# A change to a kernel

A Trainium2 kernel in raw Bass. Each change is traced through the code before it is run; then its result is given, and at the end why.

## The inputs

From the reference program:

~~~python
D_MODEL = 1024
BATCH = 1
SEQ = 256
DEPTH = 2
N_MIXERS = 2
HEAD_DIM = 64
N_HEADS = D_MODEL // HEAD_DIM
ATTN_WIDTH = N_HEADS * HEAD_DIM
ROPE_THETA = 10000.0
NORM_EPS = 1e-6
NSA_KV_HEADS = 2
NSA_GROUP = N_HEADS // NSA_KV_HEADS
NSA_KV_WIDTH = NSA_KV_HEADS * HEAD_DIM
NSA_BRANCHES = 3
CMP_LEN = 32
CMP_STRIDE = 16
CMP_HIDDEN = 256
SLC_LEN = 64
SLC_TOP = 16
WIN_LEN = 512
NSA_IN = ATTN_WIDTH + 6 * NSA_KV_WIDTH + ATTN_WIDTH + NSA_BRANCHES * N_HEADS
SLC_Q_BLOCK = 32
WIN_Q_BLOCK = 128
DIL_PATTERNS = ((128, 1), (512, 4), (2048, 16))
DIL_GROUP_HEADS = (N_HEADS - 2 * (N_HEADS // 3), N_HEADS // 3, N_HEADS // 3)
DIL_IN = 4 * ATTN_WIDTH
DIL_Q_BLOCK = 32
DEPTH_2 = 1
CONV_A_WIDTH = 512
CONV_A_K = 3
DN_HEADS = 8
DN_DK = 128
DN_DV = 128
DN_CONV_K = 5
CHUNK = 64
DN_QK = DN_HEADS * DN_DK
DN_VW = DN_HEADS * DN_DV
N_BRANCH = 2
D_FF = 2816
N_MOD = 9
EPS = 1e-6
IN_COLS = sum(SPLIT_SIZES)
SPLIT_OFFSETS = tuple(int(v) for v in np.cumsum(SPLIT_SIZES)[:-1])
def setup_inputs(seed=0):
    out = dict(first_inputs(seed))
    for name, value in second_inputs(seed + 1).items():
        if name != "x":
            out[name + "_2"] = value
    return out
def setup_inputs(seed=0):
    import zlib
    import numpy as np
    out = dict(_drawn_inputs(seed))
    spreads = {}
    factors = {'norm_g': 3.882,
     'ada_b': 3.415,
     'nsa_pe_k': 8.0,
     'nsa_pe_v': 7.076,
     'nsa_ck_w1': 3.04,
     'nsa_ck_w2': 2.987,
     'norm_ffn1_2': 5.51,
     'norm_mix_2': 2.919,
     'a_log_fwd_2': 2.958,
     'dn_norm_2': 63.535,
     'norm_ffn2_2': 21.918,
     'norm_final_2': 8.697}
    for name, (base, spread) in spreads.items():
        noise = np.random.default_rng([zlib.crc32(name.encode()), seed]).standard_normal(out[name].shape)
        drawn = base * np.exp(spread * noise) if base else spread * noise
        out[name] = jnp.asarray(drawn.astype(out[name].dtype))
    for name, factor in factors.items():
        out[name] = (out[name] * factor).astype(out[name].dtype)
    return out
~~~

## The kernel

This version passes the check below. Parts that the changes do not touch are left out, as marked.

~~~python
from contextlib import ExitStack
import numpy as np
import concourse.bass as bass
from concourse import mybir
P = 128
T = 256
TT = T // P
D = 1024
KC = D // P
NH, DH = 16, 64
G, HG = 2, 8
SCALE = DH ** -0.5
CMP_LEN, CMP_STRIDE, CMP_HIDDEN = 32, 16, 256
NCMP = (T - CMP_LEN) // CMP_STRIDE + 1
# ... lines 15 to 17 left out
DN_HEADS, DN_D = 8, 128
CONV_A = 512
EPS = 1e-6
# ... lines 21 to 26 left out
AX = mybir.AxisListType.X
CHUNKS = 2
UNIT = 512 * CHUNKS
RING = 6
SPLIT = 4
# ... lines 32 to 38 stand in the diff
    def add(name, a):
        nonlocal at
        a = np.asarray(a, np.float32).reshape(P, -1)
        parts.append(a)
        where[name] = (at, at + a.shape[1])
        at += a.shape[1]
    add("ident", np.eye(P))
    add("ones", np.ones((P, P)))
# ... lines 47 to 51 left out
    add("mask_4", np.where(causal & ((q - k) % 4 == 0), 0.0, NEG))
    add("mask_16", np.where(causal & ((q - k) % 16 == 0), 0.0, NEG))
    t = p[:, None] + P * np.arange(TT)[None, :]
    cmp_end = CMP_STRIDE * np.arange(NCMP) + CMP_LEN - 1
    add("mask_cmp", np.where(cmp_end[None, None, :] <= t[:, :, None], 0.0, NEG))
    half = DH // 2
    inv = (np.float32(10000.0) ** (-np.arange(half, dtype=np.float32) / np.float32(half))).astype(np.float32)
    ang = (t.astype(np.float32)[:, :, None] * inv[None, None, :]).astype(np.float32)
    cos, sin = np.cos(ang), np.sin(ang)
# ... lines 61 to 69 stand in the diff
    add("cum_fwd", j <= i)
    add("cum_bwd", j >= i)
    add("minus_half", np.full((P, 1), -0.5))
    add("after", j > i)
    add("before", j < i)
    add("half", np.full((P, 1), 0.5))
    return np.ascontiguousarray(np.concatenate(parts, 1)), where
CONST_TABLE, CONST_AT = constants()
class Plan:
    def __init__(self, stages):
# ... lines 80 to 86 left out
        for kind, key, lots, freers in stages:
            first = len(self.units)
# ... lines 89 to 115 left out
def column_units(w, width_cols, kc_total, kc=CHUNKS):
    lots = []
    for k0 in range(0, kc_total, kc):
        kn = min(kc, kc_total - k0)
        dmas, at = [], 0
# ... lines 121 to 131 left out
GATE_W = 416
def first_stages(A):
    both = {0: ("dve", "act"), 1: ("dve", "act")}
# ... lines 135 to 177 left out
    both = {0: ("dve", "act"), 1: ("dve", "act")}
# ... lines 179 to 217 left out
def build(nc, A, const_ap, out, last_block=2):
    ctx = ExitStack()
    with ctx:
# ... lines 221 to 225 left out
        def C(name):
            a, b = CONST_AT[name]
            return const[:, a:b]
        ident, ones = C("ident"), C("ones")
# ... lines 230 to 234 left out
        rows = sb("rows", [P, 3, P])
# ... lines 236 to 254 left out
        bank = [ctx.enter_context(nc.psum_tensor(f"bank{i}", [P, 512], F32))[:, :] for i in range(8)]
        class Space:
            def __init__(self, at=0, memory=None, end=ARENA):
                self.at, self.memory, self.end = at, arena if memory is None else memory, end
            def take(self, *shape):
                n = 1
                for s in shape:
                    n *= s
                assert self.at + n <= self.end, (self.at, n)
                view = self.memory[:, self.at:self.at + n]
                self.at += n
                names = "abcd"[:len(shape)]
                if len(shape) > 1:
                    view = view.rearrange(f"p ({' '.join(names)}) -> p {' '.join(names)}",
                                          **dict(zip(names, shape)))
                return view
# ... lines 271 to 356 left out
        def gemm(pe, stage, j, left, ready, n, kc_total=KC):
# ... lines 358 to 361 left out
            for u in units:
# ... lines 363 to 370 left out
                for tt in range(TT):
# ... lines 372 to 375 left out
                    for k in range(kn):
# ... lines 377 to 379 left out
                        mm = pe.matmul(b, x_lo, w, start=False, stop=False)
# ... lines 381 to 383 left out
                for tt in range(TT):
                    for k in range(kn):
                        x_hi, _ = left(k0 + k, tt)
                        mm = pe.matmul(bank[2 * (o % 2) + tt][:, 0:n], x_hi, lo[:, k * n:(k + 1) * n],
# ... lines 388 to 403 left out
        def turn(pe, name, b, blocks):
# ... lines 405 to 407 left out
            for src, kin, mout, col in blocks:
                mm = pe.transpose(bank[4 + i % 2][0:mout, col:col + kin], src, ident[0:kin, 0:kin])
# ... lines 410 to 416 left out
        def copy(eng, dst, src):
            return eng.tensor_copy(dst, src) if eng is nc.vector else eng.copy(dst, src)
# ... lines 419 to 455 left out
        def ada_beside(n0, i):
            n, kk = n0 + i // 8, i % 8
# ... lines 458 to 461 left out
        def ada_sum(pe, n):
# ... lines 463 to 467 left out
            if n % 6 < 4:
                for c in range(4):
                    mm = pe.matmul(bank[7][:, c:c + 1], acc[:, c * P:(c + 1) * P], ones[:, 0:1],
                                   start=True, stop=True)
            else:
                for c in range(4):
                    r = 4 * n + c
                    mm = pe.matmul(bank[6][:, c * P:(c + 1) * P], ones, acc[:, c * P:(c + 1) * P],
# ... lines 476 to 524 left out
            pool.tensor_tensor(stat[:, i, 2, :], stat[:, i, 1, :], C("minus_half").broadcast_to([P, TT]),
                               ALU.pow).then_inc(rstd_ready, 1)
# ... lines 527 to 582 left out
        def turned_left_act(act, name, banks, pair=None):
# ... lines 584 to 586 left out
        def turned_left_dve(dve, name, banks, pair=None):
# ... lines 588 to 626 left out
        blocks = nsa.take(2, CMP_LEN // 2, G, NCMP)
# ... lines 628 to 784 left out
        def nsa_dve(dve, link):
# ... lines 786 to 846 left out
            for tt in range(TT):
                mask = C("mask_cmp").rearrange("p (t n) -> p t n", t=TT)[:, tt:tt + 1, :]
                for odd in range(2):
                    half = bank[6 + odd][:, tt * HG * NCMP:(tt + 1) * HG * NCMP]
# ... lines 851 to 978 left out
        def nsa_pe(pe):
# ... lines 980 to 999 left out
            for kv in range(2):
# ... lines 1001 to 1003 left out
                for u, unit in enumerate(plan.outputs["cmp", kv][1]):
                    await_unit(pe, unit)
                    for k in range(2 * CHUNKS):
                        j = 2 * CHUNKS * u + k
                        mm = pe.matmul(bank[6 + kv][0:G * NCMP, 0:CMP_HIDDEN],
# ... lines 1009 to 1021 left out
            for g in range(G):
                for c in range(2):
                    mm = pe.matmul(bank[7][0:HG * NCMP, 256 + g * DH:256 + (g + 1) * DH],
# ... lines 1025 to 1038 left out
            for tt in range(TT):
                for h in range(NH):
                    g = h // HG
                    at = (tt * HG + h // 2) * NCMP
                    mm = pe.matmul(bank[6 + h % 2][:, at:at + NCMP],
# ... lines 1044 to 1134 left out
        def dil_act(act):
# ... lines 1136 to 1153 left out
            act.activation(lse_e, lse, ACT.Exp).then_inc(lse_exp, 1)
# ... lines 1155 to 1231 left out
        mix = Space(0)
        qkT = mix.take(2 * DN_HEADS, T)
        under_z = Space(mix.at)
        z_gain = mix.take(TT, D)
# ... lines 1236 to 1241 stand in the diff
        a_rate = mix.take(2 * DN_HEADS)
        dn_gain = mix.take(P)
        g_in = mix.take(TT, 2 * DN_HEADS)
        g_cum = mix.take(TT, 2 * DN_HEADS)
        g_off = mix.take(2 * DN_HEADS)
        g_rows = mix.take(T)
        qk_sum = mix.take(2, TT, DN_HEADS)
        k_len = mix.take(TT, DN_HEADS)
        q_scale = mix.take(TT, DN_HEADS)
        y_ss, y_ms, y_r = [mix.take(DN_HEADS, TT) for _ in range(3)]
# ... lines 1252 to 1268 left out
        v_hat = xn.rearrange("p t (h d) -> p t h d", h=DN_HEADS)
        y_b = qkT[:, 0:DN_HEADS, :].rearrange("p h (t d) -> p t h d", t=TT)
# ... lines 1271 to 1302 left out
        def copy_padded(who, b):
            if turn_reader("qkv", b) == who:
# ... lines 1305 to 1308 left out
                copy(eng, padded_out(b), turn_bank("qkv", b).rearrange("p (h t) -> p h t", h=2)).then_inc(turn_read[who], 1)
        def mix_dve(dve, link):
# ... lines 1311 to 1356 left out
            dve.wait_ge(qk_sum_read, 1)
            link(dve.reciprocal(beta_k[:, :, 0:8], qk_sum[:, 1, :, :]))
            o = plan.outputs["ba", 0][0]
            for tt in range(TT):
# ... lines 1361 to 1366 stand in the diff
                    dve.tensor_copy(pad_a[:, 2 * b:2 * b + 2, 1:T + 1],
                                    turn_bank("prod", b).rearrange("p (h t) -> p h t", h=2)).then_inc(turn_read["dve"], 1)
            await_turns_read(dve, "prod", range(2))
            for tap in range(3):
# ... lines 1371 to 1422 left out
        def read_rows(who):
            if turn_reader("grow") == who:
                await_turn(ENG[who], "grow")
                copy(ENG[who], g_rows[0:16, :], turn_bank("grow")[0:16, 0:T]).then_inc(turn_read[who], 1)
        def mix_act(act):
            act.wait_ge(rows_in, 16 * 5)
            act.activation(a_rate, head_row[:, 0:16], ACT.Exp).then_inc(rate_ready, 1)
            act.wait_ge(pads_ready, 1)
            stream_end["act"] = plan.outputs["a_out", 1][1][-1]
            for b in range(12):
                if b % 2 == 0:
                    for tt in range(TT):
# ... lines 1435 to 1437 left out
                        act.copy(tok[:, (b // 2) % 2, tt, :], gemm_bank("qkv", b // 2, tt)[:, :]).then_inc(
# ... lines 1439 to 1451 left out
            for tt in range(TT):
                await_output(act, "ca", 0, tt)
                act.copy(ca_b[:, tt, :], gemm_bank("ca", 0, tt)[:, :]).then_inc(bank_free["act", tt], 1)
            act.wait_ge(sp_ready, 1)
            act.activation(sp_e, sp_abs, ACT.Exp, scale=-1.0).then_inc(sp_exp, 1)
            act.wait_ge(sp_sum, 1)
            act.activation(sp_l, sp_u, ACT.Ln).then_inc(sp_ln, 1)
            for tt in range(TT):
                await_output(act, "ca", 1, tt)
                act.copy(ca_c[:, tt, :], gemm_bank("ca", 1, tt)[:, :]).then_inc(bank_free["act", tt], 1)
            stream_ahead("act", "ca", 2)
            for p in range(8):
# ... lines 1464 to 1466 left out
                act.activation(sq[:, p % 2, :, :], qkT[:, 2 * p:2 * p + 2, :], ACT.Square).then_inc(sq_ready, 1)
# ... lines 1468 to 1472 left out
            for tt in range(TT):
                await_output(act, "z", 0, tt)
                act.activation(z_gain[:, tt, 0:512], gemm_bank("z", 0, tt)[:, :], ACT.Silu).then_inc(bank_free["act", tt], 1)
# ... lines 1476 to 1480 left out
            for tt in range(TT):
                await_output(act, "z", 1, tt)
                act.activation(z_gain[:, tt, 512:1024], gemm_bank("z", 1, tt)[:, :], ACT.Silu).then_inc(bank_free["act", tt], 1)
            sig_all = sig.rearrange("p t g d -> p t (g d)")
            for j in range(4):
                at = GATE_W * (j + 1) - 32
# ... lines 1487 to 1492 left out
            act.wait_ge(d["y"], 2 * DN_HEADS)
# ... lines 1494 to 1503 left out
        def mix_pool(pool):
# ... lines 1505 to 1509 left out
            pool.tensor_tensor(k_len.rearrange("p t h -> p (t h)"), qk_sum[:, 1, :, :].rearrange("p t h -> p (t h)"),
                               C("half").broadcast_to([P, n]), ALU.pow).then_inc(k_len_ready, 1)
            pool.wait_ge(k_len_ready, 2)
            pool.tensor_tensor(qs, qs, C("minus_half").broadcast_to([P, n]), ALU.pow).then_inc(k_len_ready, 1)
# ... lines 1514 to 1527 left out
        def mix_pe(pe):
# ... lines 1529 to 1550 left out
            pe.matmul(bank[6][:, 40:48], C("before"), g_log[:, 1, 8:16], start=True, stop=True).then_inc(g_summed, 1)
            for p in range(8):
                pe.wait_ge(sq_ready, p + 1)
                for h in range(2):
                    c = 2 * p + h
                    for tt in range(TT):
                        col = (c // 8) * 16 + tt * 8 + c % 8
                        mm = pe.matmul(bank[7][:, col:col + 1], sq[:, p % 2, h, tt * P:(tt + 1) * P], ones[:, 0:1],
                                       start=True, stop=True)
                mm.then_inc(qk_summed_pair, 1)
# ... lines 1561 to 1586 left out
            turn_tokens(pe, "y_b", lambda tt, c: y_b[:, tt, c, :], range(4))
            for j in range(2):
                gemm(pe, "b_out", j, from_lhs, "y_b", 512)
            for b in range(4):
                pe.wait_ge(merged_ready, 2 if b < 2 else 4)
                turn_tokens(pe, "merged", lambda tt, c: sig[:, tt, 0, c * P:(c + 1) * P], [b])
# ... lines 1593 to 1624 stand in the diff
                    pe.wait_ge(bank_free[e, tt], plan.free_count(e, tt, plan.outputs["a_out", 1][0]))
# ... lines 1626 to 1838 stand in the diff
            norm_left_dve(dve, 2)
            ffn_dve(dve, "ffn1", 2, range(18, 24))
            norm_dve(dve, 3, link)
            norm_left_dve(dve, 3)
# ... lines 1843 to 1910 left out
        def _(act):
            at = 0
            for ap, n in param_rows(A):
                act.dma_start(rows[at:at + n, 0, :], ap).then_inc(params_in, 16)
                at += n
            act.dma_start(rows[0:120, 1, :], A["conv_dn_2"][0].rearrange("k (r c) -> (k r) c", c=P)).then_inc(params_in, 16)
            act.dma_start(rows[0:24, 2, :], A["ada_b"][0].rearrange("(r c) -> r c", c=P)).then_inc(params_in, 16)
            act.dma_start(rows[24:48, 2, :], A["ada_b"][1].rearrange("(r c) -> r c", c=P)).then_inc(params_in, 16)
            act.dma_start(rows[48:120, 2, :], A["b_ada_2"][0].rearrange("(r c) -> r c", c=P)).then_inc(params_in, 16)
# ... lines 1920 to 2026 left out
~~~

## The check

Each version is built for the chip and then run in the instruction-level simulator with its race detector on. The run must end, and the outputs must be finite and agree with the reference within bounds. A version can fail by a data race, a semaphore race, a deadlock, NaN or inf, wrong values, a read of memory that it has not written, or a refusal by the build. The simulator fills memory that was never written with NaN and refuses most reads of bytes that still belong to an earlier tile.

## Change 1, to the kernel above

~~~diff
--- before.py
+++ after.py
@@ -32,7 +32,8 @@
 POOL_STAGES = ("dil", "ffn1_up", "qkv", "ba", "ca")
 SUMS = 4
 DIL_MASK = ((0, 6, "window"), (6, 11, 4), (11, 16, 16))
-N_LEVELS = 7
+N_LEVELS = 6
+HALF = P // 2
 def constants():
     p = np.arange(P)
     parts, where, at = [], {}, 0
@@ -61,9 +62,11 @@
     add("rope_cos", np.concatenate([cos, cos], -1))
     add("rope_sin", np.concatenate([-sin, sin], -1))
     add("head_block", np.where(p[:, None] // NCMP == np.arange(HG)[None, :], 1.0, 0.0))
+    row, col = p[:, None] % HALF, np.arange(HALF)[None, :]
+    add("ident_half", row == col)
     for lv in range(N_LEVELS):
         s = 1 << lv
-        add(f"level_{lv}", (p[:, None] // (2 * s) == p[None, :] // (2 * s)) & (p[:, None] // s != p[None, :] // s))
+        add(f"level_{lv}", (row // (2 * s) == col // (2 * s)) & (row // s != col // s))
     j, i = p[:, None], p[None, :]
     add("incl_fwd", np.where(j <= i, 0.0, NEG))
     add("incl_bwd", np.where(j >= i, 0.0, NEG))
@@ -1236,6 +1239,7 @@
         sig = mix.take(TT, 2, D)
         beta = mix.take(TT, 2 * DN_HEADS)
         beta_k = mix.take(TT, 2 * DN_HEADS)
+        beta_near, beta_far = mix.take(TT, DN_HEADS), mix.take(TT, DN_HEADS)
         g_log = mix.take(TT, 2 * DN_HEADS)
         sp_x, sp_abs, sp_e, sp_u, sp_l = [mix.take(TT, 2 * DN_HEADS) for _ in range(5)]
         head_row = mix.take(4 * DN_HEADS)
@@ -1361,6 +1365,11 @@
                 dve.wait_ge(bank_free["act", tt], plan.free_count("act", tt, o))
             link(dve.tensor_tensor(beta_k[:, :, 8:16], beta_k[:, :, 0:8], beta[:, :, 8:16], ALU.mult))
             link(dve.tensor_tensor(beta_k[:, :, 0:8], beta_k[:, :, 0:8], beta[:, :, 0:8], ALU.mult))
+            for tt in range(TT):
+                near, far = slice(8 * tt, 8 * tt + 8), slice(8 - 8 * tt, 16 - 8 * tt)
+                dve.tensor_copy(beta_near[:, tt, :], beta_k[:, tt, near])
+                ins = dve.tensor_copy(beta_far[:, tt, :], beta_k[:, tt, far])
+            link(ins)
             for b in range(2):
                 if turn_reader("prod", b) == "dve":
                     await_turn(dve, "prod", b)
@@ -1593,32 +1602,53 @@
             for j in range(2):
                 gemm(pe, "mix_out", j, from_lhs, "merged", 512)
         LV = N_LEVELS - 1
-        FAR = (2, 2)
+        ROUNDS = DN_HEADS // 4
+        ORDER = ((0, 0), (1, 0), (0, 1), (1, 1))
+        TOP, BOTTOM = slice(0, HALF), slice(HALF, P)
         class Lane:
             def __init__(self, n, space):
                 self.bank = bank[4 * n:4 * n + 4]
-                self.shifted = space.take(2, TT, P)
-                self.decay = space.take(2, 3, P)
-                self.mix = space.take(2, 3, P)
-                self.far = space.take(2, P)
-                self.coupling = space.take(2 * TT, P)
-                self.level = space.take(2, 2 * TT, P)
-                self.X = space.take(2 * TT, P)
-                self.Y = space.take(2 * TT, P)
-                self.LX = space.take(2 * TT, P)
-                self.u = space.take(2 * TT, P)
-                self.rhs = self.shifted
-                self.o = space.take(TT, P)
+                at = space.at
+                self.decay = space.take(2, 2, 3, P)
+                under = Space(at, space.memory, space.at)
+                self.u_near, self.u_far = under.take(2, TT, P), under.take(2, TT, P)
+                self.mix = space.take(2, 2, 3, P)
+                self.far = space.take(2, 2, P)
+                at = space.at
+                self.coupling = space.take(2, 2 * TT, P)
+                under = Space(at, space.memory, space.at)
+                self.rhs, self.o = under.take(2, TT, P), under.take(2, TT, P)
+                self.blocks = space.take(8, HALF)
+                at = space.at
+                self.level = space.take(2, 8, HALF)
+                self.inverse = Space(at, space.memory, space.at).take(2, 2 * TT, P)
+                self.X, self.Y = space.take(8, HALF), space.take(8, HALF)
+                self.LX = space.take(8, HALF)
+                self.LX6 = self.LX[:, 0:2 * TT, :]
         lanes = [Lane(0, Space(0, lane_mem[:, :], 2 * SPLIT * UNIT)), Lane(1, Space(mix.at))]
-        PAIRS = DN_HEADS // 2
-        d_names = ["products", "shifted", "decay", "system", "first", "first_turned", "first_x", "lx", "lx_copied",
-                   "stepped", "updated", "z_near", "u_near", "w", "rhs", "z_far", "u_far", "o", "o_scaled", "squared",
-                   "mean", "rms", "y", "level"]
+        d_names = ["rows", "shifted", "decay", "products", "system", "mixed", "blocks", "level", "first", "first_turned",
+                   "first_x", "lx", "lx_copied", "x_stepped", "y_stepped", "x_updated", "y_updated", "lx6", "lx6_copied",
+                   "corner", "inverse", "z_near", "u_near", "w", "rhs", "z_far", "u_far", "o", "o_scaled",
+                   "squared", "mean", "rms", "y"]
         d = {n: sem("delta_" + n) for n in d_names}
-        def at_level(h, s):
-            return (h // 2) * 2 * LV + 2 * (s - 1) + h % 2 + 1
-        def masked_level(h, s):
-            return (h // 2) * 2 * (LV + 1) + 2 * s + h % 2 + 1
+        def head(r, n, a=0):
+            return 4 * r + 2 * n + a
+        def at_head(r, n, a):
+            return 4 * r + 2 * a + n + 1
+        def at_lane(r, n):
+            return 2 * r + n + 1
+        def at_level(r, n, s):
+            return 2 * LV * r + 2 * (s - 1) + n + 1
+        def masked_level(r, n, s):
+            return 2 * (LV + 1) * r + 2 * s + n + 1
+        def rows_bank(L, a):
+            return L.bank[3 - a]
+        def in_halves(pe, out, left, right):
+            for m in range(8):
+                for half in (TOP, BOTTOM):
+                    mm = pe.matmul(out[half, m * HALF:(m + 1) * HALF], left[half, m, :], right(half, m),
+                                   start=True, stop=True)
+            return mm
         def delta_pe(pe):
             for tt in range(TT):
                 for e in ("dve", "act"):
@@ -1626,213 +1656,268 @@
             await_turns_read(pe, "grow", [0])
             await_turns_read(pe, "v", range(4))
             pe.wait_ge(mod_ready, 30)
-            for pair in range(PAIRS):
-                heads = (2 * pair, 2 * pair + 1)
-                for h in heads:
-                    b = lanes[h % 2].bank
-                    if pair:
-                        pe.wait_ge(d["o_scaled"], h - 1)
+            for r in range(ROUNDS):
+                for n, a in ORDER:
+                    L = lanes[n]
+                    if r and a == 0:
+                        pe.wait_ge(d["o_scaled"], at_lane(r - 1, n))
                     for dr in range(2):
-                        c = dr * DN_HEADS + h
-                        pe.matmul(b[3][:, dr * T:(dr + 1) * T], ident[0:16, c:c + 1].broadcast_to([16, P]),
-                                  g_rows[0:16, :], start=True, stop=True)
+                        c = dr * DN_HEADS + head(r, n, a)
+                        mm = pe.matmul(rows_bank(L, a)[:, dr * T:(dr + 1) * T], ident[0:16, c:c + 1].broadcast_to([16, P]),
+                                       g_rows[0:16, :], start=True, stop=True)
+                    mm.then_inc(d["rows"], 1)
+                for n, a in ORDER:
+                    L, h = lanes[n], head(r, n, a)
                     kT, qT = qkT[:, DN_HEADS + h, :], qkT[:, h, :]
-                    for i, (jt, it) in enumerate(((0, 0), (1, 1), (0, 1), (1, 0))):
-                        pe.matmul(b[0][:, i * P:(i + 1) * P], kT[:, jt * P:(jt + 1) * P], kT[:, it * P:(it + 1) * P],
+                    pairs = ((0, 0), (1, 1), (0, 1), (1, 0))
+                    if a:
+                        pe.wait_ge(d["system"], at_head(r, n, 0))
+                    for i, (jt, it) in enumerate(pairs):
+                        pe.matmul(L.bank[0][:, i * P:(i + 1) * P], kT[:, jt * P:(jt + 1) * P], kT[:, it * P:(it + 1) * P],
                                   start=True, stop=True)
-                        mm = pe.matmul(b[1][:, i * P:(i + 1) * P], kT[:, jt * P:(jt + 1) * P],
+                    if a:
+                        pe.wait_ge(d["mixed"], at_head(r, n, 0))
+                    for i, (jt, it) in enumerate(pairs):
+                        mm = pe.matmul(L.bank[1][:, i * P:(i + 1) * P], kT[:, jt * P:(jt + 1) * P],
                                        qT[:, it * P:(it + 1) * P], start=True, stop=True)
                     mm.then_inc(d["products"], 1)
-                for h in heads:
-                    L = lanes[h % 2]
-                    pe.wait_ge(d["first"], h + 1)
-                    for m in range(4):
-                        mm = pe.transpose(L.bank[0][:, m * P:(m + 1) * P], L.Y[:, m, :], ident)
-                    mm.then_inc(d["first_turned"], 1)
+                for n, L in enumerate(lanes):
+                    pe.wait_ge(d["first"], at_lane(r, n))
+                    in_halves(pe, L.bank[0], L.Y, lambda half, m: ident[half, half]).then_inc(d["first_turned"], 1)
                 for s in range(1, LV + 1):
-                    for h in heads:
-                        L = lanes[h % 2]
-                        pe.wait_ge(d["level"], masked_level(h, s))
+                    for n, L in enumerate(lanes):
+                        pe.wait_ge(d["level"], masked_level(r, n, s))
                         if s == 1:
-                            pe.wait_ge(d["first_x"], h + 1)
+                            pe.wait_ge(d["first_x"], at_lane(r, n))
                         else:
-                            pe.wait_ge(d["updated"], at_level(h, s - 1))
-                        for m in range(4):
-                            mm = pe.matmul(L.bank[0][:, m * P:(m + 1) * P], L.level[:, s % 2, m, :], L.X[:, m, :],
+                            pe.wait_ge(d["x_updated"], at_level(r, n, s - 1))
+                        in_halves(pe, L.bank[0], L.level[:, s % 2, :, :],
+                                  lambda half, m: L.X[half, m, :]).then_inc(d["lx"], 1)
+                    for n, L in enumerate(lanes):
+                        if s == 1:
+                            pe.wait_ge(d["mixed"], at_head(r, n, 1))
+                        else:
+                            pe.wait_ge(d["y_updated"], at_level(r, n, s - 1))
+                        pe.wait_ge(d["lx_copied"], at_level(r, n, s))
+                        in_halves(pe, L.bank[1], L.Y, lambda half, m: L.LX[half, m, :]).then_inc(d["x_stepped"], 1)
+                        in_halves(pe, L.bank[2], L.LX, lambda half, m: L.Y[half, m, :]).then_inc(d["y_stepped"], 1)
+                for n, L in enumerate(lanes):
+                    pe.wait_ge(d["x_updated"], at_level(r, n, LV))
+                    for a in range(2):
+                        for tt in range(TT):
+                            c = (2 * a + tt) * HALF
+                            pe.matmul(L.bank[0][BOTTOM, c:c + HALF], L.coupling[TOP, a, tt, BOTTOM],
+                                      L.X[TOP, 4 * a + tt, :], start=True, stop=True)
+                            mm = pe.matmul(L.bank[0][TOP, c:c + HALF], L.coupling[BOTTOM, a, 2 + tt, TOP],
+                                           L.X[BOTTOM, 4 * a + 2 + tt, :], start=True, stop=True)
+                    mm.then_inc(d["lx6"], 1)
+                for n, L in enumerate(lanes):
+                    pe.wait_ge(d["lx6_copied"], at_lane(r, n))
+                    pe.wait_ge(d["y_updated"], at_level(r, n, LV))
+                    for a in range(2):
+                        for tt in range(TT):
+                            c = (2 * a + tt) * HALF
+                            pe.matmul(L.bank[1][TOP, c:c + HALF], L.LX6[BOTTOM, 2 * a + tt, :],
+                                      L.inverse[BOTTOM, a, tt, BOTTOM], start=True, stop=True)
+                            mm = pe.matmul(L.bank[1][BOTTOM, c:c + HALF], L.LX6[TOP, 2 * a + tt, :],
+                                           L.inverse[TOP, a, 2 + tt, TOP], start=True, stop=True)
+                    mm.then_inc(d["corner"], 1)
+                for n, L in enumerate(lanes):
+                    pe.wait_ge(d["inverse"], at_lane(r, n))
+                    for a in range(2):
+                        for tt in range(TT):
+                            c = (2 * a + tt) * P
+                            mm = pe.matmul(L.bank[2][:, c:c + P], L.inverse[:, a, 3 * tt, :], v_hat[:, tt, head(r, n, a), :],
                                            start=True, stop=True)
-                        mm.then_inc(d["lx"], 1)
-                    for h in heads:
-                        L = lanes[h % 2]
-                        pe.wait_ge(d["lx_copied"], at_level(h, s))
-                        for m in range(4):
-                            if s < LV:
-                                pe.matmul(L.bank[1][:, m * P:(m + 1) * P], L.Y[:, m, :], L.LX[:, m, :],
-                                          start=True, stop=True)
-                            mm = pe.matmul(L.bank[2][:, m * P:(m + 1) * P], L.LX[:, m, :], L.Y[:, m, :],
+                    mm.then_inc(d["z_near"], 1)
+                for n, L in enumerate(lanes):
+                    pe.wait_ge(d["u_near"], at_lane(r, n))
+                    for a in range(2):
+                        for dr in range(2):
+                            c = (2 * a + 1 - dr) * P
+                            mm = pe.matmul(L.bank[3][:, c:c + P], L.far[:, a, dr, :], L.u_near[:, a, dr, :],
                                            start=True, stop=True)
-                        mm.then_inc(d["stepped"], 1)
-                for h in heads:
-                    L = lanes[h % 2]
-                    pe.wait_ge(d["updated"], at_level(h, LV))
-                    pe.matmul(L.bank[3][:, 0:P], L.Y[:, 0, :], v_hat[:, 0, h, :], start=True, stop=True)
-                    pe.matmul(L.bank[3][:, P:2 * P], L.Y[:, 3, :], v_hat[:, 1, h, :], start=True,
-                              stop=True).then_inc(d["z_near"], 1)
-                for h in heads:
-                    L = lanes[h % 2]
-                    pe.wait_ge(d["u_near"], h + 1)
-                    pe.matmul(L.bank[0][:, 0:P], L.far[:, 0, :], L.u[:, 0, :], start=True, stop=True)
-                    pe.matmul(L.bank[0][:, P:2 * P], L.far[:, 1, :], L.u[:, 3, :], start=True,
-                              stop=True).then_inc(d["w"], 1)
-                for h in heads:
-                    L = lanes[h % 2]
-                    pe.wait_ge(d["rhs"], h + 1)
-                    pe.matmul(L.bank[3][:, 0:P], L.Y[:, 1, :], L.rhs[:, 0, 0, :], start=True, stop=True)
-                    pe.matmul(L.bank[3][:, P:2 * P], L.Y[:, 2, :], L.rhs[:, 0, 1, :], start=True,
-                              stop=True).then_inc(d["z_far"], 1)
-                for h in heads:
-                    L = lanes[h % 2]
-                    pe.wait_ge(d["u_far"], h + 1)
-                    for tt, terms in enumerate((((0, 0, 0), (1, 0, 2), (1, 2, 3)), ((0, 1, 1), (0, 2, 0), (1, 1, 3)))):
-                        for i, (dr, blk, m) in enumerate(terms):
-                            mm = pe.matmul(L.bank[1][:, tt * P:(tt + 1) * P], L.mix[:, dr, blk, :], L.u[:, m, :],
-                                           start=(i == 0), stop=(i == 2))
+                    mm.then_inc(d["w"], 1)
+                for n, L in enumerate(lanes):
+                    pe.wait_ge(d["rhs"], at_lane(r, n))
+                    for a in range(2):
+                        for tt in range(TT):
+                            c = (2 * a + tt) * P
+                            mm = pe.matmul(L.bank[0][:, c:c + P], L.inverse[:, a, 2 - tt, :], L.rhs[:, a, tt, :],
+                                           start=True, stop=True)
+                    mm.then_inc(d["z_far"], 1)
+                for n, L in enumerate(lanes):
+                    pe.wait_ge(d["u_far"], at_lane(r, n))
+                    for a in range(2):
+                        near, far = L.u_near[:, a, :, :], L.u_far[:, a, :, :]
+                        for tt, terms in enumerate((((0, 0, near[:, 0, :]), (1, 2, near[:, 1, :]), (1, 0, far[:, 0, :])),
+                                                    ((1, 1, near[:, 1, :]), (0, 2, near[:, 0, :]), (0, 1, far[:, 1, :])))):
+                            c = (2 * a + tt) * P
+                            for i, (dr, blk, u) in enumerate(terms):
+                                mm = pe.matmul(L.bank[1][:, c:c + P], L.mix[:, a, dr, blk, :], u,
+                                               start=(i == 0), stop=(i == 2))
                     mm.then_inc(d["o"], 1)
             pe.wait_ge(d["y"], 2 * DN_HEADS)
+        def per_head(row, r, n):
+            h = head(r, n)
+            return row[:, :, h:h + 2].rearrange("p t (a o) -> p a t o", o=1).broadcast_to([P, 2, TT, P])
+        def in_four(b):
+            return b.rearrange("p (a t i) -> p a t i", a=2, t=TT)
+        def flat(x):
+            return x.rearrange("p m i -> p (m i)")
         def delta_dve(dve, link):
             link.wait()
             dve.wait_ge(z_gained, 2)
             dve.wait_ge(k_len_ready, 3)
-            for pair in range(PAIRS):
-                heads = (2 * pair, 2 * pair + 1)
-                for h in heads:
-                    L = lanes[h % 2]
-                    dve.wait_ge(d["products"], h + 1)
+            for r in range(ROUNDS):
+                for n, a in ORDER:
+                    L = lanes[n]
+                    dve.wait_ge(d["rows"], at_head(r, n, a))
                     for dr, name in enumerate(("incl_fwd", "incl_bwd")):
                         mask = C(name).rearrange("p (o i) -> p o i", o=1).broadcast_to([P, TT, P])
-                        ins = dve.tensor_tensor(L.shifted[:, dr, :, :],
-                                                L.bank[3][:, dr * T:(dr + 1) * T].rearrange("p (t i) -> p t i", t=TT),
+                        ins = dve.tensor_tensor(L.decay[:, a, dr, 0:TT, :],
+                                                rows_bank(L, a)[:, dr * T:(dr + 1) * T].rearrange("p (t i) -> p t i", t=TT),
                                                 mask, ALU.add)
                     ins.then_inc(d["shifted"], 1)
-                for h in heads:
-                    L = lanes[h % 2]
-                    kk, kq = L.bank[0], L.bank[1]
-                    dve.wait_ge(d["decay"], h + 1)
+                def system(n, a):
+                    L, h = lanes[n], head(r, n, a)
+                    kk = L.bank[0]
+                    dve.wait_ge(d["decay"], at_head(r, n, a))
+                    dve.wait_ge(d["products"], at_head(r, n, a))
+                    if r:
+                        dve.wait_ge(d["y"], 8 * (r - 1) + 4 * (n + 1))
                     for dr in range(2):
                         for tt in range(TT):
                             bk = beta_k[:, tt, dr * DN_HEADS + h:dr * DN_HEADS + h + 1]
-                            dve.scalar_tensor_tensor(L.coupling[:, 2 * dr + tt, :], kk[:, tt * P:(tt + 1) * P], bk,
-                                                     L.decay[:, dr, tt, :], ALU.mult, ALU.mult)
-                        ins = dve.tensor_tensor(L.far[:, dr, :], kk[:, (2 + dr) * P:(3 + dr) * P], L.decay[:, dr, 2, :],
-                                                ALU.mult)
-                    ins.then_inc(d["system"], 1)
-                    dve.tensor_tensor(L.mix[:, 0, :, :], kq[:, 0:3 * P].rearrange("p (b i) -> p b i", b=3),
-                                      L.decay[:, 0, :, :], ALU.mult)
-                    dve.tensor_tensor(L.mix[:, 1, 0:2, :], kq[:, 0:2 * P].rearrange("p (b i) -> p b i", b=2),
-                                      L.decay[:, 1, 0:2, :], ALU.mult)
-                    dve.tensor_tensor(L.mix[:, 1, 2, :], kq[:, 3 * P:4 * P], L.decay[:, 1, 2, :], ALU.mult)
-                for h in heads:
-                    L = lanes[h % 2]
-                    dve.wait_ge(d["level"], masked_level(h, 0))
-                    dve.tensor_tensor(L.Y, ident.rearrange("p (o i) -> p o i", o=1).broadcast_to([P, 4, P]),
+                            dve.scalar_tensor_tensor(L.coupling[:, a, 2 * dr + tt, :], kk[:, tt * P:(tt + 1) * P], bk,
+                                                     L.decay[:, a, dr, tt, :], ALU.mult, ALU.mult)
+                    dve.tensor_tensor(L.far[:, a, :, :], kk[:, 2 * P:4 * P].rearrange("p (b i) -> p b i", b=2),
+                                      L.decay[:, a, :, 2, :], ALU.mult).then_inc(d["system"], 1)
+                def mixed(n, a):
+                    L, kq = lanes[n], lanes[n].bank[1]
+                    dve.tensor_tensor(L.mix[:, a, 0, :, :], kq[:, 0:3 * P].rearrange("p (b i) -> p b i", b=3),
+                                      L.decay[:, a, 0, :, :], ALU.mult)
+                    dve.tensor_tensor(L.mix[:, a, 1, 0:2, :], kq[:, 0:2 * P].rearrange("p (b i) -> p b i", b=2),
+                                      L.decay[:, a, 1, 0:2, :], ALU.mult)
+                    dve.tensor_tensor(L.mix[:, a, 1, 2, :], kq[:, 3 * P:4 * P], L.decay[:, a, 1, 2, :],
+                                      ALU.mult).then_inc(d["mixed"], 1)
+                for a in range(2):
+                    for n in range(2):
+                        system(n, a)
+                    for n in range(2):
+                        mixed(n, a)
+                for n, L in enumerate(lanes):
+                    dve.wait_ge(d["level"], masked_level(r, n, 0))
+                    dve.tensor_tensor(L.Y, C("ident_half").rearrange("p (o i) -> p o i", o=1).broadcast_to([P, 8, HALF]),
                                       L.level[:, 0, :, :], ALU.subtract).then_inc(d["first"], 1)
                 for s in range(1, LV + 1):
-                    for h in heads:
-                        L = lanes[h % 2]
-                        dve.wait_ge(d["stepped"], at_level(h, s))
+                    for n, L in enumerate(lanes):
+                        dve.wait_ge(d["x_stepped"], at_level(r, n, s))
+                        if s > 1:
+                            dve.wait_ge(d["x_updated"], at_level(r, n, s - 1))
+                        dve.tensor_tensor(flat(L.X), flat(L.X), L.bank[1][:, :], ALU.subtract).then_inc(d["x_updated"], 1)
+                        dve.wait_ge(d["y_stepped"], at_level(r, n, s))
+                        if s == 1:
+                            dve.wait_ge(d["first"], at_lane(r, n))
+                        else:
+                            dve.wait_ge(d["y_updated"], at_level(r, n, s - 1))
                         if s < LV:
-                            dve.tensor_tensor(L.X.rearrange("p m i -> p (m i)"), L.X.rearrange("p m i -> p (m i)"),
-                                              L.bank[1][:, :], ALU.subtract)
-                        if s == 1:
-                            dve.wait_ge(d["first"], h + 1)
+                            dve.tensor_tensor(flat(L.Y), flat(L.Y), L.bank[2][:, :], ALU.subtract).then_inc(d["y_updated"], 1)
                         else:
-                            dve.wait_ge(d["updated"], at_level(h, s - 1))
-                        dve.tensor_tensor(L.Y.rearrange("p m i -> p (m i)"), L.Y.rearrange("p m i -> p (m i)"),
-                                          L.bank[2][:, :], ALU.subtract).then_inc(d["updated"], 1)
-                for h in heads:
-                    L = lanes[h % 2]
-                    dve.wait_ge(d["z_near"], h + 1)
-                    dve.tensor_scalar(L.u[:, 0, :], L.bank[3][:, 0:P], beta_k[:, 0, h:h + 1], None, ALU.mult)
-                    dve.tensor_scalar(L.u[:, 3, :], L.bank[3][:, P:2 * P], beta_k[:, 1, DN_HEADS + h:DN_HEADS + h + 1],
-                                      None, ALU.mult).then_inc(d["u_near"], 1)
-                for h in heads:
-                    L = lanes[h % 2]
-                    dve.wait_ge(d["w"], h + 1)
-                    dve.tensor_tensor(L.rhs[:, 0, 0, :], v_hat[:, 1, h, :], L.bank[0][:, 0:P], ALU.subtract)
-                    dve.tensor_tensor(L.rhs[:, 0, 1, :], v_hat[:, 0, h, :], L.bank[0][:, P:2 * P],
+                            inverse = L.inverse.rearrange("p a m i -> p (a m) i")
+                            dve.memset(L.inverse[TOP, :, 2:4, BOTTOM], 0.0)
+                            dve.memset(L.inverse[BOTTOM, :, 0:2, TOP], 0.0)
+                            for half in (TOP, BOTTOM):
+                                ins = dve.tensor_tensor(inverse[half, :, half], L.Y[half, :, :],
+                                                        L.bank[2][half, :].rearrange("p (m i) -> p m i", m=8), ALU.subtract)
+                            ins.then_inc(d["y_updated"], 1)
+                for n, L in enumerate(lanes):
+                    dve.wait_ge(d["z_near"], at_lane(r, n))
+                    dve.tensor_tensor(L.u_near, in_four(L.bank[2]), per_head(beta_near, r, n), ALU.mult).then_inc(d["u_near"], 1)
+                for n, L in enumerate(lanes):
+                    h = head(r, n)
+                    dve.wait_ge(d["w"], at_lane(r, n))
+                    dve.tensor_tensor(L.rhs, v_hat[:, :, h:h + 2, :].rearrange("p t a i -> p a t i"), in_four(L.bank[3]),
                                       ALU.subtract).then_inc(d["rhs"], 1)
-                for h in heads:
-                    L = lanes[h % 2]
-                    dve.wait_ge(d["z_far"], h + 1)
-                    dve.tensor_scalar(L.u[:, 1, :], L.bank[3][:, 0:P], beta_k[:, 1, h:h + 1], None, ALU.mult)
-                    dve.tensor_scalar(L.u[:, 2, :], L.bank[3][:, P:2 * P], beta_k[:, 0, DN_HEADS + h:DN_HEADS + h + 1],
-                                      None, ALU.mult).then_inc(d["u_far"], 1)
-                for h in heads:
-                    L = lanes[h % 2]
-                    dve.wait_ge(d["o"], h + 1)
-                    if pair:
-                        dve.wait_ge(d["y"], 2 * (h - 1))
-                    dve.tensor_tensor(L.o, L.bank[1][:, 0:T].rearrange("p (t i) -> p t i", t=TT),
-                                      q_scale[:, :, h:h + 1].broadcast_to([P, TT, P]), ALU.mult).then_inc(d["o_scaled"], 1)
-                for h in heads:
-                    L = lanes[h % 2]
-                    dve.wait_ge(d["squared"], h + 1)
-                    dve.tensor_scalar(y_ms[:, h, :], y_ss[:, h, :], 1.0 / DN_D, EPS, ALU.mult, ALU.add).then_inc(d["mean"], 1)
-                for h in heads:
-                    L = lanes[h % 2]
-                    dve.wait_ge(d["rms"], h + 1)
-                    for tt in range(TT):
-                        dve.scalar_tensor_tensor(y_b[:, tt, h, :], L.o[:, tt, :], y_r[:, h, tt:tt + 1],
-                                                 z_gain[:, tt, h * P:(h + 1) * P], ALU.mult, ALU.mult).then_inc(d["y"], 1)
+                for n, L in enumerate(lanes):
+                    dve.wait_ge(d["z_far"], at_lane(r, n))
+                    dve.tensor_tensor(L.u_far, in_four(L.bank[0]), per_head(beta_far, r, n), ALU.mult).then_inc(d["u_far"], 1)
+                for n, L in enumerate(lanes):
+                    dve.wait_ge(d["o"], at_lane(r, n))
+                    dve.tensor_tensor(L.o, in_four(L.bank[1]), per_head(q_scale, r, n), ALU.mult).then_inc(d["o_scaled"], 1)
+                for n, L in enumerate(lanes):
+                    h = head(r, n)
+                    dve.wait_ge(d["squared"], at_lane(r, n))
+                    dve.tensor_scalar(y_ms[:, h:h + 2, :], y_ss[:, h:h + 2, :], 1.0 / DN_D, EPS, ALU.mult,
+                                      ALU.add).then_inc(d["mean"], 1)
+                for n, L in enumerate(lanes):
+                    dve.wait_ge(d["rms"], at_lane(r, n))
+                    for a in range(2):
+                        h = head(r, n, a)
+                        for tt in range(TT):
+                            dve.scalar_tensor_tensor(y_b[:, tt, h, :], L.o[:, a, tt, :], y_r[:, h, tt:tt + 1],
+                                                     z_gain[:, tt, h * P:(h + 1) * P], ALU.mult, ALU.mult).then_inc(d["y"], 1)
         def delta_act(act):
-            for pair in range(PAIRS):
-                heads = (2 * pair, 2 * pair + 1)
-                for h in heads:
-                    L = lanes[h % 2]
-                    act.wait_ge(d["shifted"], h + 1)
+            for r in range(ROUNDS):
+                for n, a in ORDER:
+                    L = lanes[n]
+                    act.wait_ge(d["shifted"], at_head(r, n, a))
                     for dr in range(2):
-                        c = dr * DN_HEADS + h
+                        c = dr * DN_HEADS + head(r, n, a)
                         for tt in range(TT):
-                            act.activation(L.decay[:, dr, tt, :], L.shifted[:, dr, tt, :], ACT.Exp,
+                            act.activation(L.decay[:, a, dr, tt, :], L.decay[:, a, dr, tt, :], ACT.Exp,
                                            bias=g_in[:, tt, c:c + 1])
-                        it = 1 - dr
-                        ins = act.activation(L.decay[:, dr, 2, :], L.bank[3][:, dr * T + it * P:dr * T + (it + 1) * P],
+                        at = dr * T + (1 - dr) * P
+                        ins = act.activation(L.decay[:, a, dr, 2, :], rows_bank(L, a)[:, at:at + P],
                                              ACT.Exp, bias=g_off[:, c:c + 1])
                     ins.then_inc(d["decay"], 1)
-                for h in heads:
-                    L = lanes[h % 2]
-                    act.wait_ge(d["first_turned"], h + 1)
-                    act.copy(L.X.rearrange("p m i -> p (m i)"), L.bank[0][:, :]).then_inc(d["first_x"], 1)
+                for n, L in enumerate(lanes):
+                    act.wait_ge(d["system"], at_head(r, n, 1))
+                    coupling = L.coupling.rearrange("p a m i -> p (a m) i")
+                    for half in (TOP, BOTTOM):
+                        ins = act.copy(L.blocks[half, :, :], coupling[half, :, half])
+                    ins.then_inc(d["blocks"], 1)
+                for n, L in enumerate(lanes):
+                    act.wait_ge(d["first_turned"], at_lane(r, n))
+                    act.copy(flat(L.X), L.bank[0][:, :]).then_inc(d["first_x"], 1)
                 for s in range(1, LV + 1):
-                    for h in heads:
-                        L = lanes[h % 2]
-                        act.wait_ge(d["lx"], at_level(h, s))
-                        act.copy(L.LX.rearrange("p m i -> p (m i)"), L.bank[0][:, :]).then_inc(d["lx_copied"], 1)
-                for h in heads:
-                    L = lanes[h % 2]
-                    act.wait_ge(d["o_scaled"], h + 1)
-                    for tt in range(TT):
-                        ins = act.activation(L.rhs[:, 1, tt, :], L.o[:, tt, :], ACT.Square, accum_out=y_ss[:, h, tt:tt + 1])
+                    for n, L in enumerate(lanes):
+                        act.wait_ge(d["lx"], at_level(r, n, s))
+                        act.copy(flat(L.LX), L.bank[0][:, :]).then_inc(d["lx_copied"], 1)
+                for n, L in enumerate(lanes):
+                    act.wait_ge(d["lx6"], at_lane(r, n))
+                    act.copy(flat(L.LX6), L.bank[0][:, 0:T]).then_inc(d["lx6_copied"], 1)
+                for n, L in enumerate(lanes):
+                    act.wait_ge(d["corner"], at_lane(r, n))
+                    corner = L.bank[1][:, 0:T].rearrange("p (a t i) -> p a t i", a=2, t=TT)
+                    act.mul(L.inverse[TOP, :, 0:2, BOTTOM], corner[TOP, :, :, :], -1.0)
+                    act.mul(L.inverse[BOTTOM, :, 2:4, TOP], corner[BOTTOM, :, :, :], -1.0).then_inc(d["inverse"], 1)
+                for n, L in enumerate(lanes):
+                    act.wait_ge(d["o_scaled"], at_lane(r, n))
+                    for a in range(2):
+                        h = head(r, n, a)
+                        for tt in range(TT):
+                            ins = act.activation(L.rhs[:, a, tt, :], L.o[:, a, tt, :], ACT.Square,
+                                                 accum_out=y_ss[:, h, tt:tt + 1])
                     ins.then_inc(d["squared"], 1)
         def delta_pool(pool):
-            for pair in range(PAIRS):
-                heads = (2 * pair, 2 * pair + 1)
+            for r in range(ROUNDS):
                 for s in range(LV + 1):
-                    for h in heads:
-                        L = lanes[h % 2]
+                    for n, L in enumerate(lanes):
                         if s == 0:
-                            pool.wait_ge(d["system"], h + 1)
+                            pool.wait_ge(d["blocks"], at_lane(r, n))
                         if s == 2:
-                            pool.wait_ge(d["first"], h + 1)
+                            pool.wait_ge(d["first"], at_lane(r, n))
                         if s > 2:
-                            pool.wait_ge(d["lx"], at_level(h, s - 2))
-                        elif pair:
-                            pool.wait_ge(d["lx"], at_level(h - 2, LV))
-                        pool.tensor_tensor(L.level[:, s % 2, :, :], L.coupling,
-                                           C(f"level_{s}").rearrange("p (o i) -> p o i", o=1).broadcast_to([P, 4, P]),
+                            pool.wait_ge(d["lx"], at_level(r, n, s - 2))
+                        pool.tensor_tensor(L.level[:, s % 2, :, :], L.blocks,
+                                           C(f"level_{s}").rearrange("p (o i) -> p o i", o=1).broadcast_to([P, 8, HALF]),
                                            ALU.mult).then_inc(d["level"], 1)
-                for h in heads:
-                    pool.wait_ge(d["mean"], h + 1)
-                    pool.tensor_tensor(y_r[:, h, :], y_ms[:, h, :], C("minus_half").broadcast_to([P, TT]),
+                for n in range(2):
+                    h = head(r, n)
+                    pool.wait_ge(d["mean"], at_lane(r, n))
+                    pool.tensor_tensor(y_r[:, h:h + 2, :], y_ms[:, h:h + 2, :],
+                                       C("minus_half").rearrange("p (o i) -> p o i", o=1).broadcast_to([P, 2, TT]),
                                        ALU.pow).then_inc(d["rms"], 1)
         def second_dve(dve, link):
             norm_dve(dve, 2, link)
~~~

### Trace

1. The hunks in order:
   - Constants: `N_LEVELS` goes from 7 to 6, `HALF` = 64, and `ident_half` and the `level_*` masks become [128, 64].
   - mix: `beta_near` and `beta_far` are taken, [P, 2, 8] each.
   - mix_dve: four `tensor_copy` fill them, then `link(ins)`.
   - Lane: new sizes, with three overlays (`u_near`/`u_far` on `decay`, `rhs`/`o` on `coupling`, `inverse` on `level`), and 33 delta semaphores for 24.
   - delta_pe/dve/act/pool: two rounds of four heads, 64-wide diagonal blocks, and a corner step that replaces level 6.

2. Masks and space. `row` is `p % 64`, so levels 0 to 5 join blocks up to 64 wide, and LV = 5. Lane floats are decay 1536, mix 1536, far 512, coupling 1024, blocks 512, level 1024, and X, Y, LX 1536: 7680 in all. Lane 0 ends at 2·4·1024 = 8192, so it fits. The overlays also fit: 1024 in 1536, 1024 in 1024, 1024 in 1024. Lane 1 grew by 1536 floats in the arena, plus 32 for the betas. `ARENA` is not printed, so that total cannot be formed.

3. Counts. `ORDER` issues (0,0), (1,0), (0,1), (1,1), and `at_head` gives 1, 2, 3, 4, then 5 to 8 in round 1. DVE's `system` and `mixed` loops run `a` outside and `n` inside, the same order. `at_level` gives 1, 2 for s=1, 9, 10 for s=5, and 11 for r=1. `masked_level` advances by 12 per round, matching six masks on two lanes. `y` rises by 8 a round to 16, which meets `pe.wait_ge(d["y"], 2 * DN_HEADS)`. Each semaphore is raised by one engine.

4. Does the start hang? PE issues all four rows products first. DVE does all four `shifted`, ACT all four `decay`. Products with a=1 wait for `system` and `mixed` of a=0, which need only a=0 products and decay. ACT's `blocks` waits for `system(n,1)`, Pool's level 0 for `blocks`, DVE's `first` for level 0. No wait points back.

5. Banks at the start. Rows use banks 3 and 2, products 0 and 1. Bank 2 holds a=1 rows until ACT's last `decay` read; `y_stepped` at s=1 overwrites it. PE first waits `mixed` for (n,1), and `system(n,1)` ahead of it on DVE waited `decay`. Bank 0 is rewritten by the turn after `first`, which DVE issues behind every `system`. In round 1 the wait on `o_scaled` covers banks 0 to 3: DVE's reads for `u_near`, `rhs`, `u_far` and `o` precede that increment.

6. Level loop, s=1, a middle s and s=5. `lx` reads X after `x_updated(s-1)` and rewrites bank 0 after PE has waited `lx_copied(s-1)`. Could ACT overwrite LX while `y_stepped(s-1)` reads it? ACT waits `lx(s)`, queued on PE after `y_stepped(s-1)`, and the Trainium skill's TensorE page says matmuls start and complete in program order. Could DVE overwrite X under `y_stepped`? That matmul reads only LX and Y. Y is written after `y_stepped`, which stands behind `x_stepped` on PE, so both readers of Y are done.

7. The `inverse` overlay destroys both level slots at s=5. Their last reader, `lx(5)`, is ahead of `y_stepped(5)`. Pool's next write to a slot waits `blocks` of round 1, far behind `z_far`. Pool's s=1 write in round 1 has no wait of its own, but follows s=0 and touches per-partition ranges whose old readers have finished.

8. Algebra of the corner. With X = Yᵀ, the update is Y − LXᵀY. Forward: `coupling[TOP, a, tt, BOTTOM]` against `X[TOP, 4a+tt]` gives LX in BOTTOM rows; `LX6[BOTTOM]` against `inverse[BOTTOM, a, tt, BOTTOM]` gives TOP rows, negated into `inverse[TOP, :, 0:2, BOTTOM]`. Backward is the mirror at 2+tt. The two `memset` fill the remaining quarters. Every quarter of `inverse` is written before `z_near`, and `bank[0][:, 0:T]` is written on both halves before its copy.

9. Ordering of heads and tiles. `z_near` uses blocks 0 and 3, `z_far` blocks 2 and 1; `w` for dr goes to tile 1−dr. `beta_near` takes forward for tile 0 and backward for tile 1, `beta_far` the opposite. The six `o` terms equal the old (0,0,0), (1,0,2), (1,2,3) and (0,1,1), (0,2,0), (1,1,3), reordered. `y_b` overlays q of its own head only, after that head's products, so round 1 still has q of heads 4 to 7.

10. Other overlays. `u_near` covers decay after DVE has issued `mixed` and `far`. `rhs` and `o` cover coupling after `lx6` and `blocks`. Round 1's coupling overwrites `rhs` after DVE waited `squared` and `y` (4, then 8). Round 1's `shifted` covers u behind rows, behind `o`. Each has a wait.

11. Row tiles in one bank. `in_halves` writes `out[TOP]` from rows 0–63 and `out[BOTTOM]` from rows 64–127, back to back. Is that a collision? The skill's PSUM page quotes AWS that different row tiles must not access the same bank at once, while its measured error concerns one bank × quadrant. Here the halves write different quadrants. `lx6` and `corner` cross the halves, but within each stage the quadrants stay disjoint, and waits separate them from earlier writers. By the measured rule this is clean; a checker using the bank alone would object.

12. The new copies read `beta_k` just written on DVE. Is there a wait? The body of `link` is left out. The printed chain `link(reciprocal)` followed by a dependent `link(tensor_tensor)` needs a wait inside `link`; whether it follows the increment or rides on the next linked instruction is not shown. The copies' own readers are covered by `link(ins)` and `link.wait()`.

13. Operand forms: DVE and ACT use at most three free dimensions, at most one PSUM input each, and start partitions 0 or 64 alike on both inputs. Pool touches SBUF only.

14. Forecast: no certain fault in the printed lines. The riskiest new access is `inverse` over `level`, closed by `dve.wait_ge(d["y_stepped"], at_level(r, n, s))`. What remains is a possible race (row tiles in one bank, the copies after `link`) and the unseen arena size. The version should pass.

Verdict before the run: it passes the check (chance of passing: 68 in 100).

### Result

The version passed the check. It also gave the right result on a Trainium2 chip.

## Why change 1 passed

A near version failed with a data race:

~~~text
RaceCondition: Serialization hazard (Pool instruction with Q7 core 4 writing SBUF partitions 64-79 then Pool instruction with Q7 core 0 writing SBUF partitions 64-79): the earlier instruction is Pool instruction #125 and engine Pool is only synchronized with Pool instructions through #124 when the current instruction issues; two Q7 cores both reading, or both writing, the same 16 SBUF partitions at the same time can corrupt data and hang the Pool engine (seen on trn2 hardware). Make the Pool engine wait for the earlier instruction's completion before it issues the current one.
Earlier instruction:
[cut]
~~~

From that version to this one:

~~~diff
--- before.py
+++ after.py
@@ -1629,5 +1629,5 @@
         d_names = ["rows", "shifted", "decay", "products", "system", "mixed", "blocks", "level", "first", "first_turned",
                    "first_x", "lx", "lx_copied", "x_stepped", "y_stepped", "x_updated", "y_updated", "lx6", "lx6_copied",
-                   "corner", "inverse", "zeroed", "z_near", "u_near", "w", "rhs", "z_far", "u_far", "o", "o_scaled",
+                   "corner", "inverse", "z_near", "u_near", "w", "rhs", "z_far", "u_far", "o", "o_scaled",
                    "squared", "mean", "rms", "y"]
         d = {n: sem("delta_" + n) for n in d_names}
@@ -1725,5 +1725,4 @@
                 for n, L in enumerate(lanes):
                     pe.wait_ge(d["inverse"], at_lane(r, n))
-                    pe.wait_ge(d["zeroed"], at_lane(r, n))
                     for a in range(2):
                         for tt in range(TT):
@@ -1827,4 +1826,6 @@
                         else:
                             inverse = L.inverse.rearrange("p a m i -> p (a m) i")
+                            dve.memset(L.inverse[TOP, :, 2:4, BOTTOM], 0.0)
+                            dve.memset(L.inverse[BOTTOM, :, 0:2, TOP], 0.0)
                             for half in (TOP, BOTTOM):
                                 ins = dve.tensor_tensor(inverse[half, :, half], L.Y[half, :, :],
@@ -1913,8 +1914,4 @@
                                            C(f"level_{s}").rearrange("p (o i) -> p o i", o=1).broadcast_to([P, 8, HALF]),
                                            ALU.mult).then_inc(d["level"], 1)
-                for n, L in enumerate(lanes):
-                    pool.wait_ge(d["lx"], at_level(r, n, LV))
-                    pool.memset(L.inverse[TOP, :, 2:4, BOTTOM], 0.0)
-                    pool.memset(L.inverse[BOTTOM, :, 0:2, TOP], 0.0).then_inc(d["zeroed"], 1)
                 for n in range(2):
                     h = head(r, n)
~~~

The easiest place to break was the zeroing of two corners of `inverse`. Each corner covers only half the partitions, so one `memset` must start at partition 64.

The near version put it on Pool: `pool.memset(L.inverse[BOTTOM, :, 0:2, TOP], 0.0)`. Pool's cores are counted from the operand's start, so core 0 writes partitions 64-79 there. In an operand starting at 0, such as the level masks, core 4 writes them. The message names core 4, then core 0. The rule is the message's: Pool must wait for the earlier instruction first.

That version had only `pool.wait_ge(d["lx"], at_level(r, n, LV))`. For lane 0 this shows lane 0's last mask finished, but not lane 1's, issued after it. The likely pair is lane 1's mask and lane 0's BOTTOM memset; the print does not identify #125.

Here `dve.memset(L.inverse[BOTTOM, :, 0:2, TOP], 0.0)` does the zeroing, so the printed delta-stage Pool instructions all start at partition 0. The DVE memsets stand behind `y_stepped`, after `lx(5)` on PE. PE learns of them through `y_updated`, `corner` and `inverse`.

The trace in hindsight. The forecast was right. Step 7, with step 8, decided the overlay: `inverse` is written after the last reader of `level`, and every quarter is filled before `z_near`. One number in step 2 can be checked against the diff: the old lane held 6144 floats and the new one holds 7680, so lane 1 grew by 1536 floats. The forecast does not rest on it, since the arena total could not be formed.

The trace omits one risk: step 13 says only "Pool touches SBUF only" and never asks at which partition Pool operands start. That question separates this version from the near one.

The passing run settles the doubts of step 2 (arena size), step 11 (row tiles in one bank, different quadrants) and step 12 (copies after `link`) for this version; the correct chip result agrees. Steps 2 and 12 rested on left-out lines, and said so.

To carry over. When an instruction on half the partitions is put on Pool, compare its start partition with those of Pool instructions possibly still running: different starts give the same partitions to different cores. A wait that proves only another lane's work done does not order them.
